# A change to a kernel

A Trainium2 kernel in raw Bass. Each change is traced through the code before it is run; then its result is given, and at the end why.

## The inputs

From the reference program:

~~~python
D_MODEL = 1024
BATCH = 1
SEQ = 256
DEPTH = 2
CTX_LEN = 256
GRID_W = 64
N_MIXERS = 4
Q_BLOCK = 128
ROPE_THETA = 10000.0
NORM_EPS = 1e-6
N_MOD = 9
D_FF = 2816
NEG_INF = -1e30
DA_QK_DIM = 64
DA_HEADS = D_MODEL // (2 * DA_QK_DIM)
DA_V_DIM = 2 * DA_QK_DIM
DA_QKV = 2 * DA_HEADS * 2 * DA_QK_DIM + DA_HEADS * DA_V_DIM
GA_HEAD_DIM = 128
GA_HEADS = D_MODEL // GA_HEAD_DIM
GA_KV_HEADS = 2
MLA_HEADS = 16
MLA_Q_RANK = 256
MLA_KV_RANK = 128
MLA_NOPE_DIM = 64
MLA_ROPE_DIM = 32
MLA_V_DIM = 64
SWA_HEAD_DIM = 64
SWA_HEADS = D_MODEL // SWA_HEAD_DIM
SWA_KV_HEADS = 2
WINDOW = 128
BAND = Q_BLOCK + 2 * WINDOW
DEPTH_2 = 1
HEAD_DIM = 64
DSA_GROUPS = ((128, 1), (512, 4), (2048, 16))
DSA_HEADS_PER_GROUP = 4
DSA_HEADS = DSA_HEADS_PER_GROUP * len(DSA_GROUPS)
MOBA_HEADS = 8
MOBA_BLOCK = 256
MOBA_TOPK = 3
MOBA_Q_CHUNK = 64
D_FF_2 = ((8 * D_MODEL // 3 + 127) // 128) * 128
DSA_WIDTH = DSA_HEADS * HEAD_DIM
MOBA_WIDTH = MOBA_HEADS * HEAD_DIM
EPS = 1e-6
NEG = -1e30
def setup_inputs(seed=0):
    out = dict(first_inputs(seed))
    for name, value in second_inputs(seed + 1).items():
        if name != "x":
            out[name + "_2"] = value
    return out
def setup_inputs(seed=0):
    import zlib
    import numpy as np
    out = dict(_drawn_inputs(seed))
    spreads = {}
    factors = {'da_subln': 4.321,
     'ga_q_norm': 8.0,
     'ga_k_norm': 8.0,
     'norm_ffn1_2': 8.0,
     'norm_mix_2': 8.0,
     'norm_ffn2_2': 23.447,
     'norm_final_2': 8.123}
    for name, (base, spread) in spreads.items():
        noise = np.random.default_rng([zlib.crc32(name.encode()), seed]).standard_normal(out[name].shape)
        drawn = base * np.exp(spread * noise) if base else spread * noise
        out[name] = __import__('jax').numpy.asarray(drawn.astype(out[name].dtype))
    for name, factor in factors.items():
        out[name] = (out[name] * factor).astype(out[name].dtype)
    return out
~~~

## The kernel

This version passes the check below. Parts that the changes do not touch are left out, as marked.

~~~python
import numpy as np
import concourse.bass as bass
import concourse.mybir as mybir
D = 1024
CH = D // 128
CTX, SEQ = 256, 256
TOK = CTX + SEQ
FULL, LAT = slice(0, TOK), slice(CTX, TOK)
DFF = 2816
FCH = DFF // 128
EPS = 1e-6
MASKED = -1e30
# ... lines 13 to 21 left out
GA_HEADS, GA_KV, GA_DIM = 8, 2, 128
# ... lines 23 to 25 left out
LAMBDA_INIT = 0.2
MODS = 9 * CH
ADA_SLOTS = 4
# ... lines 29 to 35 stand in the diff
for _name, _n in (("norm_g", 2 * 6 * CH), ("norm2", 4 * CH), ("subln", 1), ("qnorm", 1), ("knorm", 1),
                  ("slopes", 20), ("lambda", 4 * DA_QK), ("ada_b", 2 * MODS)):
    COL[_name] = _at
# ... lines 39 to 50 left out
def sub_blocks():
# ... lines 52 to 54 left out
    ada, at = {}, ADA_FIRST
# ... lines 56 to 61 left out
    for n, (kind, tok_in, tok_out, layer, part) in enumerate(spec):
# ... lines 63 to 96 left out
LEAD = {"da": 4, "ga": 9}
QUOTA = {"da": [3, 3, 3, 3] + [3, 3, 2] * 8, "ga": [2, 2, 3, 3, 3] + [2] * 7}
FILLS = {"da": [0] * 28 + [1, 1, 2, 2, 1, 1], "ga": [0] * 12 + [2, 2, 1, 1, 1, 1], "b2": [0] * 21 + [3, 3, 3, 3, 3]}
def mixer_plan(kind, t0):
# ... lines 101 to 107 stand in the diff
        for h in range(DA_HEADS):
            items = [item("q", h, 0, FULL, rope=True, par=h % 3), item("k", h, 0, FULL, rope=True, par=h % 3),
                     item("v", h, 0, FULL, par=h % 3)]
            tiles = (2, 0, 3, 1) if h < DA_HEADS - 1 else (2, 3, 0, 1)
            sets.append({"s": h, "items": items, "q": items[:1], "k": items[1:2], "v": items[2:],
                         "units": [{"qt": qt, "keys": TOK if qt >= 2 else CTX, "ocol": qt * 128} for qt in tiles]})
    elif kind == "ga":
# ... lines 115 to 120 left out
        for h in range(GA_HEADS):
            g = h // (GA_HEADS // GA_KV)
            items = [made["q", h]] + [made[w, g] for w in "kv" if h % (GA_HEADS // GA_KV) == 0]
            sets.append({"s": h, "items": items, "q": items[:1], "k": [made["k", g]], "v": [made["v", g]],
                         "units": [{"qt": qt, "keys": TOK, "ocol": qt * 128} for qt in (2, 3)]})
    else:
        for s in range(6):
            ng = 3 if s < 2 else 1
            items = [item(w, s, g, LAT, par=s % 2) for g in range(ng) for w in "qkv"]
# ... lines 130 to 132 left out
    for st in sets:
# ... lines 134 to 138 left out
        if kind == "da" and st["s"] == DA_HEADS - 1:
            st["outs"] = [{"s": st["s"], "tok": LAT, "after": U - 3}, {"s": st["s"], "tok": slice(0, CTX), "after": U - 1}]
        else:
            st["outs"] = [{"s": st["s"], "tok": FULL if kind == "da" else LAT, "after": U - 1}]
    for n, x in enumerate(x for st in sets for x in st["outs"]):
# ... lines 144 to 150 stand in the diff
        entry = [op, x, None]
        if op in ("ss", "rot", "vtr", "T", "oss"):
            entry[2] = turns
            turns += 1
        if op == "rot":
            ropes += 1
            x["rope_n"] = ropes
        if op == "ss":
            norms += 1
            x["norm_n"] = norms
        if op in ("ss", "vtr", "oss"):
            x["turn"] = entry[2]
        if op == "ol":
            heads += 1
        order.append(entry)
# ... lines 166 to 173 left out
    def add_T(u):
        u["blocks"] = [(g, kt) for g in range(len(u["set"]["v"])) for kt in range(u["tiles"])]
        u["turns"] = []
        for a in range(0, len(u["blocks"]), 4):
            u["turns"].append(turns)
# ... lines 179 to 194 stand in the diff
            normed_heads.append(it)
            if it["s"] == DA_HEADS - 1:
                after_scores()
                after_combination()
    def prepare_due():
# ... lines 200 to 210 stand in the diff
        if s >= len(sets):
            return []
        return [(it, k, k + 2) for it in sets[s]["items"] if it["idx"] not in begun for k in range(0, CH, 2)]
    every = sorted((it for st in sets for it in st["items"]), key=lambda it: it["idx"])
# ... lines 215 to 220 stand in the diff
            pending.append(("ss" if it["norm"] else "rot" if it["rope"] else "vtr", it, clock))
    stream = [(it, k, k + 2) for it in every[len(first):] for k in range(0, CH, 2)]
    lead = stream[:LEAD[kind]] if kind != "b2" else parts(0)
    stream = stream[len(lead):]
    for part in lead:
# ... lines 226 to 232 left out
        last = sets[-1]["s"]
# ... lines 234 to 241 left out
    for U in range(len(units) + LAG):
        done = heads
# ... lines 244 to 246 left out
        if u:
            st = u["set"]
# ... lines 249 to 254 left out
        fills = FILLS[kind][U] if not mine else 0
# ... lines 256 to 261 left out
        for part in mine[:third]:
            add_part(part)
        fill(1 if fills > 0 else 0)
        prepare_due()
        if u:
# ... lines 267 to 272 stand in the diff
        fill(1 if fills > 1 else 0)
        prepare_due()
        if old:
# ... lines 276 to 290 left out
        for part in mine[2 * third:]:
# ... lines 292 to 295 left out
    done = len(sets)
# ... lines 297 to 299 left out
def build(nc, A):
    F32, F32R = mybir.dt.float32, mybir.dt.float32r
    ACT, ALU, AX = mybir.ActivationFunctionType, mybir.AluOpType, mybir.AxisListType
    BLOCKS, COLS = sub_blocks()
    N_TILES = len(COLS)
# ... lines 305 to 309 left out
    GU0 = U0 + 2 * CH * TOK * 4
    RING0 = GU0 + 2 * FCH * TOK * 4
    MISC0 = RING0 + 2 * RING * TW * 4
    def region(start):
        at = [start]
        def take(name, shape, dt=F32):
            t = nc.alloc_sbuf_tensor_at(name, [128, *shape], dt, offset=at[0])
            at[0] += (int(np.prod(shape)) * 4 + 31) // 32 * 32
            return t
        return take, at
    take, _ = region(H0)
    h = take("h", [CH, TOK])
    take, _ = region(U0)
    u_hi, u_lo = take("u_hi", [CH, TOK], F32R), take("u_lo", [CH, TOK], F32R)
    take, _ = region(U0)
    y = take("y", [CH, TOK])
    take, _ = region(U0)
    final = take("final", [CH, SEQ])
    take, _ = region(GU0)
    gu_hi, gu_lo = take("gu_hi", [FCH, TOK], F32R), take("gu_lo", [FCH, TOK], F32R)
    take, _ = region(GU0 + 4 * TOK * 4)
    first_a = take("first_a", [7, D])
    take, _ = region(GU0 + FCH * TOK * 4)
    first_b = take("first_b", [9, D])
    take, _ = region(U0)
    sq_first = take("sq_first", [CH, TOK])
    take, _ = region(U0 + CH * TOK * 4)
    lam_t = take("lam_t", [2, DA_QK])
    take, _ = region(GU0 + (FCH - ADA_FREE) * TOK * 4)
    ada_hi = take("ada_hi", [2, D])
    take, _ = region(GU0 + (2 * FCH - ADA_FREE) * TOK * 4)
    ada_lo = take("ada_lo", [2, D])
    take, _ = region(U0 + CH * TOK * 4)
    ada_out = take("ada_out", [ADA_SLOTS, D])
    take, _ = region(GU0)
    v1 = take("v1", [4, TOK])
    take, at = region(GU0)
    q_st, k_st = take("q_st", [1536]), take("k_st", [1536])
    vT = take("vT", [768])
    v_st = take("v_st", [1536])
    prob = take("prob", [2, 1024])
# ... lines 351 to 361 stand in the diff
    mg_hi, mg_lo = take("mg_hi", [CH, SEQ], F32R), take("mg_lo", [CH, SEQ], F32R)
    dist = take("dist", [NDIST])
    sbias = take("sbias", [2, 768])
    assert at[0] <= RING0
    take, _ = region(MIX0 - (2 * SEQ + 2 * 768 + 2 * 768 + 2048) * 4)
    sig_a, sig_b = take("sig_a", [2, SEQ]), take("sig_b", [2, SEQ])
    take, _ = region(RING0)
    w_raw, w_hi = take("w_raw", [RING, TW]), take("w_hi", [RING, TW], F32R)
    take, _ = region(RING0)
    w_lo = take("w_lo", [RING, TW], F32R)
    take, at = region(MISC0)
    tab = take("tab", [NTAB])
    col = take("col", [NCOL])
    mcol = take("mcol", [2, 2 * MODS])
    a_col, g_col = take("a_col", [12, CH]), take("g_col", [12, CH])
    ones = take("ones", [128])
# ... lines 378 to 384 stand in the diff
    small = take("small", [16])
    assert at[0] <= nc.sbuf_usable_end, at[0] - nc.sbuf_usable_end
    psum = nc.alloc_psum_tensor("psum", [128, 8, 512], F32)
# ... lines 388 to 390 left out
    TURN = (3, 7)
    ident, rot = tab[:, 0:128], tab[:, 128:256]
    eps = small[:, 0:1]
    neg_lam = small[:, 1:2]
    sem = nc.alloc_semaphore
    raw_landed = [sem(f"raw_landed{i}") for i in range(RING)]
    ada_landed = [sem(f"ada_landed{i}") for i in range(ADA_SLOTS)]
    hi_ready, lo_ready, tile_used = sem("hi_ready"), sem("lo_ready"), sem("tile_used")
    cond_in, tables_in, consts_in, dist_in = sem("cond_in"), sem("tables_in"), sem("consts_in"), sem("dist_in")
    h_in = [sem("h_low_in"), sem("h_high_in")]
    set_up = sem("set_up")
    silu_c_ready, ada_dot, coefs = sem("silu_c_ready"), sem("ada_dot"), sem("coefs")
    silu_t_ready, scale_step = sem("silu_t_ready"), sem("scale_step")
    scale_in, shift_in = [sem(f"scale_in{c}") for c in range(CH)], [sem(f"shift_in{c}") for c in range(CH)]
    first_sq, first_sum, first_rstd = sem("first_sq"), sem("first_sum"), sem("first_rstd")
    shift_sum, shift_ready = sem("shift_sum"), sem("shift_ready")
    lam_sum, lam_exp, lam_ready, lam_step = sem("lam_sum"), sem("lam_exp"), sem("lam_ready"), sem("lam_step")
    h_ready, hsq_ready, hacc_ready, hss_ready = sem("h_ready"), sem("hsq_ready"), sem("hacc_ready"), sem("hss_ready")
    lat_done = sem("lat_done")
    ln_done, rstd_h_ready, rstd_y_ready = sem("ln_done"), sem("rstd_h_ready"), sem("rstd_y_ready")
    shift_hi, shift_lo, bias_in = sem("shift_hi"), sem("shift_lo"), sem("bias_in")
    full_v, full_hi, full_lo = sem("full_v"), sem("full_hi"), sem("full_lo")
    v1_ready, uhi_ready, ulo_ready = sem("v1_ready"), sem("uhi_ready"), sem("ulo_ready")
    gate_scaled, up_scaled = sem("gate_scaled"), sem("up_scaled")
    silu_ready, g_ready, ghi_ready, gu_ready = sem("silu_ready"), sem("g_ready"), sem("ghi_ready"), sem("gu_ready")
    y_evac, ysq_ready, yacc_ready, yss_ready = sem("y_evac"), sem("ysq_ready"), sem("yacc_ready"), sem("yss_ready")
    sqsum_zero, ymul_ready = sem("sqsum_zero"), sem("ymul_ready")
    out_ready, out_done = sem("out_ready"), sem("out_done")
    MS = {}
    for kind in ("da", "ga", "b2"):
        MS[kind] = {name: sem(f"{kind}_{name}") for name in (
# ... lines 422 to 427 stand in the diff
    def conds(b):
        if b["layer"] is None:
            return [(b["tok"], None)]
        both = [(slice(0, CTX), 2 * b["layer"] + 1), (LAT, 2 * b["layer"])]
# ... lines 432 to 461 left out
        (_, m), = conds({**b, "tok": LAT})
# ... lines 463 to 467 left out
        (_, m), = conds(b)
# ... lines 469 to 484 left out
    def piece_end(b, i):
        j, tok, _ = b["pieces"][i]
        if b["split"] and tok == LAT:
            splits = [x for x in BLOCKS if x["split"] and x["n"] < b["n"]]
            return lat_done, sum(len(tail_of(x, LAT)) for x in splits) + tail_of(b, LAT).index(i) + 1
        parts = len(out_parts(b["kind"]))
# ... lines 491 to 500 left out
    plans = {b["kind"]: mixer_plan(b["kind"], b["t_body"]) for b in BLOCKS if b["kind"] != "ffn"}
    def place_of(it):
        room = TOK if it["tok"] == FULL else 3 * SEQ
        return it["par"] * room + it.get("place", it["g"]) * SEQ
    def item_stage(it):
# ... lines 506 to 523 stand in the diff
            return psum[:, 4:6, 0:u["keys"]]
        n = u["keys"] * len(u["set"]["v"])
        return psum[:, b0:b0 + 2, :].rearrange("p a b -> p (a b)")[:, 0:n]
    def pv_bank(kind, s, tok=LAT):
        if kind == "da" and s == DA_HEADS - 1 and tok != LAT:
            return SUMS
        return 5 if kind == "ga" and s % 2 else PVB
    def turn_freed(S, turn):
        return S[f"turn_free{turn % 2}"], turn // 2 + 1
# ... lines 533 to 544 left out
    def _(sp):
# ... lines 546 to 569 left out
        for b in BLOCKS:
            t0 = b["t_body"]
            if b["kind"] == "ffn":
                first, body, outs = b["ada"]
# ... lines 574 to 592 left out
            elif b["kind"] == "b2":
                load_whole(A["b2_qkv"], t0, 0, RING)
                sp.wait_ge(tile_used, t0)
# ... lines 596 to 610 left out
    def _(pool):
        def rest(t):
            slot, cols = t % RING, COLS[t]
            pool.wait_ge(hi_ready, t + 1)
            step = TW // 4 if any(0 <= t - b["t_body"] < RING + b["raw"] for b in BLOCKS) else cols
            for a in range(0, cols, step):
                w = slice(a, a + step)
                last = pool.tensor_tensor(w_lo[:, slot, w], w_raw[:, slot, w], w_hi[:, slot, w].bitcast(F32), ALU.subtract)
            last.then_inc(lo_ready, 1)
# ... lines 620 to 626 stand in the diff
        scalar = nc.scalar
        def head(t):
            slot, cols = t % RING, COLS[t]
            act.wait_ge(raw_landed[slot], 16 * (t // RING + 1))
            scalar.activation(w_hi[:, slot, 0:cols], w_raw[:, slot, 0:cols], ACT.Copy).then_inc(hi_ready, 1)
# ... lines 632 to 709 left out
        def transition(b, nb):
            t0 = nb["t_body"] if nb["n"] < len(BLOCKS) else N_TILES
            def at(point):
# ... lines 713 to 717 left out
            for p, tok in enumerate(halves(b["tok_out"])):
# ... lines 719 to 731 left out
                if nb["n"] < len(BLOCKS):
                    for c in range(CH if not nb["raw"] else 0):
                        u_high(nb, p, tok, c)
                        if p == 0:
                            at(f"v{c}")
                    heads_to(t0 + 5)
# ... lines 738 to 743 stand in the diff
                if b["raw"]:
                    act.wait_ge(gate_scaled, FCH * b["rn"] + m + 1)
                    if b["shifted"]:
                        act.wait_ge(bias_in, 2 * m + 1)
                    if b["shifted"]:
                        scalar.activation(s_up[:, j, tok], s_up[:, j, tok], ACT.Silu, bias=stat[:, m % 4, 0:1]).then_inc(silu_ready, 1)
                    else:
                        scalar.activation(s_up[:, j, tok], s_up[:, j, tok], ACT.Silu).then_inc(silu_ready, 1)
                else:
# ... lines 753 to 762 stand in the diff
            t_end = b["t_out"] + b["out_tiles"]
            if b["split"]:
                mine = [i for i in range(len(pieces)) if i not in tail_of(b, halves(FULL)[1])]
# ... lines 766 to 780 left out
            if nb.get("shifted"):
                act.wait_ge(ada_dot, dots_before(2 * MODS) + ADA0)
                for x in range(CTX - SHIFT_COLS, CTX):
                    scalar.activation(u_hi[:, :, x:x + 1], shifts_of(nb), ACT.Copy).then_inc(shift_hi, 1)
            for i, (j, tok, _) in enumerate(pieces):
# ... lines 786 to 791 left out
                if b["layer"] is None:
                    if nb.get("raw"):
                        u_high(nb, 0, LAT, j)
                    square(nb, 0, LAT, j)
        def mixer(b):
            kind = b["kind"]
# ... lines 798 to 803 stand in the diff
                tile_done(x["t"])
                if b["raw"] and x["idx"] < RAW_ITEMS:
                    for c in full_chunks(x["idx"]):
                        act.wait_ge(full_v, c + 1)
                        scalar.activation(u_hi[:, c, FULL_U], h[:, c % 4, FULL_U], ACT.Copy).then_inc(full_hi, 1)
                    refill(x["t"])
# ... lines 810 to 815 stand in the diff
                    if x["sq"] >= 2:
                        act.wait_ge(S["turn_ready"], ss_turn[x["sq"] - 2] + 1)
                    ss_turn[x["sq"]] = x["turn"]
                    scalar.activation(dst, src, ACT.Copy)
                    scalar.activation(n_sq[:, x["sq"] % 2, x["tok"]], src, ACT.Square).then_inc(S["proj_evac"], 1)
                else:
# ... lines 822 to 825 left out
                    else:
                        scalar.activation(dst, src, ACT.Copy).then_inc(S["proj_evac"], 1)
                refill(x["t"])
            for op, x, turn in order:
# ... lines 830 to 835 left out
                elif op == "ss":
                    act.wait_ge(S["turn_ready"], turn + 1)
                    if normed:
# ... lines 839 to 844 stand in the diff
                    if U >= 2:
                        act.wait_ge(S["pc_ready"], U - 1)
                    n = x["keys"] * (len(x["set"]["v"]) if kind == "b2" else 1)
                    for m in range(2 if kind == "da" else 1):
                        if kind == "da":
                            src = scores_of(kind, x)[:, m, :]
                        else:
                            src = scores_of(kind, x) if kind == "ga" else sbias[:, U % 2, 0:n]
# ... lines 853 to 855 left out
                elif op == "T":
                    u, a, e = x
                    act.wait_ge(S["turn_ready"], turn + 1)
                    scalar.activation(probT[:, u["U"] % 2, a * 128:e * 128], psum[:, TURN[turn % 2], 0:(e - a) * 128],
                                      ACT.Copy).then_inc(turn_freed(S, turn)[0], 1)
# ... lines 861 to 886 left out
        def gates(b):
            scalar.preload_act_table_set(SIG_SET)
            t0 = b["t_body"] + 30
# ... lines 890 to 908 left out
    def _(dve):
        vec = nc.vector
# ... lines 911 to 928 left out
        def dot(tile, c, q, junk, out, behind=1, bias=0.0):
# ... lines 930 to 963 left out
        def hacc(nb, p, tok, c):
            if c == 0:
                return
            done = (CH - 1) * (nb["np"] + p) + c - 1
# ... lines 968 to 976 left out
        def v_part(nb, p, tok, c, r=None):
# ... lines 978 to 981 left out
        def u_low(nb, p, tok, c):
            (_, m), = conds({**nb, "tok": tok})
            dve.wait_ge(uhi_ready, u_count(nb, p, c))
            if nb["raw"]:
                last = vec.scalar_tensor_tensor(out=u_lo[:, c, tok], in0=h[:, c, tok], scalar=raw_gain(nb, c),
                                                in1=u_hi[:, c, tok].bitcast(F32), op0=ALU.mult, op1=ALU.subtract)
            elif nb["layer"] is None:
                last = vec.tensor_tensor(u_lo[:, c, tok], v1[:, c % 4, tok], u_hi[:, c, tok].bitcast(F32), ALU.subtract)
            else:
                last = vec.scalar_tensor_tensor(out=u_lo[:, c, tok], in0=v1[:, c % 4, tok], scalar=shift_of(nb, m, c),
# ... lines 992 to 1013 left out
        def transition(b, nb):
            def at(point):
# ... lines 1016 to 1049 left out
        def first_norm(b):
            one_more, g = stat[:, 0, :], COL["norm_g"]
            bias = COL["ada_b"] + CH
            vec.tensor_scalar(one_more, col[:, bias:bias + CH], 1.0, None, ALU.add).then_inc(scale_step, 1)
# ... lines 1054 to 1073 left out
            vec.tensor_tensor(small[:, 6:7], small[:, 5:6], small[:, 4:5], ALU.subtract).then_inc(lam_step, 1)
            dve.wait_ge(lam_step, 1)
            vec.tensor_scalar(neg_lam, small[:, 6:7], -LAMBDA_INIT, None, ALU.add).then_inc(lam_ready, 1)
# ... lines 1077 to 1082 stand in the diff
                    ada_tile_in(n, ada_slot(n))
                    ada(ada_tile("body", ada_slot(n)), n, SUMS)
                if body and m == ADA_STEPS - 1:
                    ada_finish(first, first + body)
                if b["raw"]:
# ... lines 1088 to 1090 left out
                    dve.wait_ge(gu_ready, FCH * f + m - 2 + 1 + PAIR0)
# ... lines 1092 to 1099 left out
                    vec.tensor_tensor(up, up, rstd[:, tok], ALU.mult).then_inc(up_scaled, 1)
                    dve.wait_ge(up_scaled, FCH * b["rn"] + m + 1)
                dve.wait_ge(silu_ready, FCH * f + m + 1)
                dve.wait_ge(tile_used, b["t_body"] + 2 * m + 2)
                if b["shifted"]:
                    dve.wait_ge(bias_in, 2 * m + 2)
                    vec.scalar_tensor_tensor(out=s_up[:, j, tok], in0=psum[:, pair_bank(m) + 1, tok], scalar=stat[:, m % 4, 1:2],
                                             in1=s_up[:, j, tok], op0=ALU.add, op1=ALU.mult).then_inc(g_ready, 1)
# ... lines 1108 to 1118 stand in the diff
                nb = BLOCKS[n + 1] if n + 1 < len(BLOCKS) else END
                weight = 1.0 if b["part"] == 1 else 0.5
                for i, (j, _, bank) in enumerate(b["pieces"]):
                    dve.wait_ge(*piece_end(b, i))
                    vec.scalar_tensor_tensor(out=h[:, j, tok], in0=psum[:, bank, tok], scalar=weight,
                                             in1=h[:, j, tok], op0=ALU.mult, op1=ALU.add).then_inc(h_ready, 1)
# ... lines 1125 to 1131 left out
            if n + 1 < len(BLOCKS) and BLOCKS[n + 1]["shifted"]:
                dve.wait_ge(shift_hi, SHIFT_COLS)
                for x in range(CTX - SHIFT_COLS, CTX):
                    vec.tensor_tensor(u_lo[:, :, x:x + 1], shifts_of(BLOCKS[n + 1]), u_hi[:, :, x:x + 1].bitcast(F32),
                                      ALU.subtract).then_inc(shift_lo, 1)
            vec.memset(sqsum[:, tok], 0.0).then_inc(sqsum_zero, 1)
            dve.wait_ge(sqsum_zero, n + 1)
            first, body, outs = b["ada"]
            first += body
            for i, (j, part, _) in enumerate(b["pieces"]):
                if b["split"] and i in tail_of(b, halves(FULL)[1]):
                    continue
                if j < len(outs) and part == FULL:
# ... lines 1145 to 1147 left out
                    if j == len(outs) - 1:
                        ada_finish(first, first + sum(outs))
                piece(b, i)
        def mixer(b):
            kind = b["kind"]
            S = MS[kind]
# ... lines 1154 to 1159 stand in the diff
            def combine(u):
                U = u["U"]
                n = u["keys"] * (len(u["set"]["v"]) if kind == "b2" else 1)
                maps = 2 if kind == "da" else 1
# ... lines 1164 to 1169 left out
                if kind != "da":
                    vec.tensor_scalar(out, prob[:, U % 2, 0:n], stat[:, U % 4, 6:7], None, ALU.mult).then_inc(S["pc_ready"], 1)
# ... lines 1172 to 1176 left out
                vec.scalar_tensor_tensor(out=out, in0=prob[:, U % 2, 512:512 + n], scalar=stat[:, U % 4, 7:8],
                                         in1=prob[:, U % 2, 0:n], op0=ALU.mult, op1=ALU.add).then_inc(S["pc_ready"], 1)
            def evacuate(it):
                dve.wait_ge(tile_used, it["t"] + 1)
                src = psum[:, item_bank(it, n_first), it["tok"]]
                if it["what"] == "q":
                    for rows, q in query_rows(it):
                        last = vec.scalar_tensor_tensor(out=q[rows, :], in0=src[rows, :], scalar=HEAD64 ** -0.5,
# ... lines 1185 to 1187 left out
                    vec.tensor_tensor(item_stage(it), src, rstd[:, it["tok"]], ALU.mult).then_inc(S["proj_evac"], 1)
# ... lines 1189 to 1206 left out
            for op, x, turn in order:
# ... lines 1208 to 1214 left out
                elif op == "ss":
# ... lines 1216 to 1218 left out
                    vec.scalar_tensor_tensor(out=item_stage(x), in0=item_stage(x), scalar=gain, in1=rs[:, x["tok"]],
                                             op0=ALU.mult, op1=ALU.mult).then_inc(S["normed"], 1)
                elif op == "rot":
                    if x["norm"]:
                        dve.wait_ge(S["normed"], x["norm_n"])
# ... lines 1224 to 1233 stand in the diff
                    vec.tensor_copy(v_st[:, place_of(x):place_of(x) + n], psum[:, TURN[turn % 2], 0:n])\
                       .then_inc(turn_freed(S, turn)[0], 1)
                elif op == "C":
                    combine(x)
                elif op == "S":
                    U = x["U"]
                    dve.wait_ge(S["s_ready"], U + 1)
                    maps = 2 if kind == "da" else 1
                    if kind == "b2":
# ... lines 1243 to 1246 left out
                        for g in range(ng):
                            vec.scalar_tensor_tensor(out=sbias[:, U % 2, g * n:g * n + n], in0=dist[:, d0 + g * n:d0 + g * n + n],
                                                     scalar=slope_col(kind, x, g), in1=scores_of(kind, x)[:, g * n:g * n + n],
                                                     op0=ALU.mult, op1=ALU.add).then_inc(S["biased"], 1)
# ... lines 1251 to 1253 left out
                        src = sbias[:, U % 2, 0:ng * n]
                    else:
                        src = scores_of(kind, x)
                    vec.tensor_reduce(stat[:, U % 4, 0:maps], src, AX.X, ALU.max, negate=True).then_inc(S["max_part"], 1)
# ... lines 1258 to 1263 left out
                elif op == "O":
# ... lines 1265 to 1277 left out
                    else:
                        for j in range(2):
                            p = slice(64 * j, 64 * j + 64)
                            last = vec.tensor_tensor(y_lo[p, s, :], psum[p, PVB, 256 * j:256 * j + 256],
# ... lines 1282 to 1293 left out
        def gates(b):
            t0 = b["t_body"] + 30
# ... lines 1296 to 1323 left out
    def _(pe):
        mm = nc.tensor.matmul
        pe.wait_ge(set_up, 2)
        def blocks(slot, out, moving, ks, first=0, start=True, stop=True, ready=None, rest_ready=None):
# ... lines 1328 to 1338 left out
        def split(t):
            pe.wait_ge(lo_ready, t + 1)
            return t % RING
# ... lines 1342 to 1355 left out
        def h_sum(nb, p, tok=None):
# ... lines 1357 to 1373 left out
        def first_phase(b, tiles, extra=()):
            before = BLOCKS[b["n"] - 1] if b["n"] else None
            split = before is not None and before["split"]
            parts = halves(b["tok"])
# ... lines 1378 to 1387 left out
                    full = [i for i, (_, _, tok) in enumerate(tiles) if tok == b["tok"]]
                    return len(tiles) - n if n == full[-1] else 1
                return 0
            def done(last, count):
# ... lines 1392 to 1430 left out
            full = [(n, t, bank) for n, (t, bank, tok) in enumerate(tiles) if tok == b["tok"]]
# ... lines 1432 to 1472 left out
        def ffn_body(b):
            tok, t0 = b["tok"], b["t_body"]
# ... lines 1475 to 1492 left out
        def output(b):
            n = b["n"]
            parts = out_parts(b["kind"])
# ... lines 1496 to 1509 left out
            for i, (j, tok, bank) in enumerate(b["pieces"]):
# ... lines 1511 to 1517 left out
                for p, (k0, k1) in enumerate(parts):
# ... lines 1519 to 1523 left out
                    else:
                        slot, at = split(t), k0
                        for hook, run in ((y_hook, lambda: y_sum(b, 0)), (h_hook, lambda: h_sum(BLOCKS[n + 1], 0))):
                            if hook and i in late and hook[0] == late.index(i) and k0 < hook[1] < k1:
                                blocks(slot, psum[:, bank, tok], moving(tok), range(at, hook[1]), first=at - k0,
                                       start=at == 0, stop=False)
                                at = hook[1]
                                run()
                        if b["kind"] == "da" and i == 0:
                            blocks(slot, psum[:, bank, tok], moving(tok), range(0, 4), stop=False, ready=ready)
                            at = 4
# ... lines 1535 to 1537 left out
                    if not (b["split"] and tok == LAT):
                        last.then_inc(tile_used, 1)
                    elif ends:
                        last.then_inc(lat_done, 1)
        def mixer(b):
# ... lines 1543 to 1553 stand in the diff
            def turn_wait(turn):
                if turn == 0:
                    pe.wait_ge(S["proj_evac"], 2)
                if turn >= 2:
                    pe.wait_ge(*turn_freed(S, turn - 2))
            for op, x, turn in order:
                if op == "first":
                    first_phase(b, [(it["t"], item_bank(it, n_first), it["tok"]) for it in x])
                elif op == "proj":
                    x, k0, k1 = x
                    if x["idx"] >= n_first + 2 and k0 == 0:
                        pe.wait_ge(S["proj_evac"], x["idx"] - 1)
# ... lines 1566 to 1588 left out
                elif op == "vtr":
                    pe.wait_ge(S["proj_evac"], x["idx"] + 1)
                    turn_wait(turn)
                    src = item_stage(x)
# ... lines 1593 to 1596 left out
                elif op == "S":
                    U, st, n = x["U"], x["set"], x["keys"]
# ... lines 1599 to 1610 left out
                    out = scores_of(kind, x)
                    if kind == "ga":
                        q = latents(st["q"][0])[:, x["qt"] * 128 - CTX:x["qt"] * 128 - CTX + 128]
# ... lines 1614 to 1623 stand in the diff
                            q0, k0 = place_of(st["q"][g]) + x["qt"] * 128, place_of(st["k"][g])
                            last = mm(out[:, g * n:g * n + n], queries[:, q0:q0 + 128], k_st[:, k0:k0 + n],
                                      start=True, stop=True)
                    last.then_inc(S["s_ready"], 1)
                elif op == "T":
                    u, a, e = x
                    pe.wait_ge(S["pc_ready"], u["U"] + 1)
                    turn_wait(turn)
# ... lines 1632 to 1635 left out
                elif op == "PV":
                    st, U = x["set"], x["U"]
                    done = x["turns"] + [it["turn"] for it in st["v"]]
                    for bank in range(2):
                        if any(n % 2 == bank for n in done):
                            pe.wait_ge(*turn_freed(S, max(n for n in done if n % 2 == bank)))
                    if U == st["first_unit"] and st["s"]:
                        if kind == "ga":
                            if st["s"] > 1:
                                pe.wait_ge(S["olo_ready"], st["s"] - 1)
                        elif kind == "da":
                            pe.wait_ge(S["o_evac"], st["s"])
# ... lines 1648 to 1655 left out
                elif op == "early":
                    d, k0, k1 = x
# ... lines 1658 to 1675 left out
        def oss(entry):
            _, x, turn = entry
# ... lines 1678 to 1681 left out
        def gates(b):
            t0 = b["t_body"] + 30
# ... lines 1684 to 1724 left out
def _tables():
    f32 = np.float32
    ident = np.eye(128, dtype=f32)
    rot = np.zeros((128, 128), f32)
# ... lines 1729 to 1731 left out
    def rope(dim):
# ... lines 1733 to 1746 left out
    parts = []
    for qt in range(2):
        parts += [d[qt * 128:qt * 128 + 128, 0:128 * (qt + 1)] for d in dsa]
    for qt in range(2):
# ... lines 1751 to 1756 left out
def kernel(**inputs):
    import concourse.bacc as bacc
    from concourse.bass_utils import run_bass_kernel_spmd
    I = {k: np.asarray(v) for k, v in inputs.items()}
# ... lines 1761 to 1781 left out
    ga = _tiles(I["ga_w_in"][0])
# ... lines 1783 to 1800 left out
~~~

## The check

Each version is built for the chip and then run in the instruction-level simulator with its race detector on. The run must end, and the outputs must be finite and agree with the reference within bounds. A version can fail by a data race, a semaphore race, a deadlock, NaN or inf, wrong values, a read of memory that it has not written, or a refusal by the build. The simulator fills memory that was never written with NaN and refuses most reads of bytes that still belong to an earlier tile.

## Change 1, to the kernel above

~~~diff
--- before.py
+++ after.py
@@ -29,7 +29,7 @@
 ADA_FIRST = 2 * CH
 ADA_FREE = 4
 ADA_STEPS = 22 - ADA_FREE
-ADA_PLAN = {0: (28, (4, 4, 3, 3, 3, 3)), 2: (28, (4, 4, 3, 3, 3, 3)), 3: (32, ())}
+ADA_PLAN = {0: (32, (3, 3, 3, 3, 2, 2)), 2: (32, (3, 3, 3, 3, 2, 2)), 3: (32, ())}
 ADA_LATENT = MODS + 5 * CH
 COL = {}
 _at = 0
@@ -101,7 +101,7 @@
     sets, t, idx, U = [], t0, 0, 0
     def item(what, s, g, tok, **more):
         nonlocal t, idx
-        it = {"what": what, "s": s, "g": g, "tok": tok, "t": t, "idx": idx, "norm": False, "rope": False, **more}
+        it = {"kind": kind, "what": what, "s": s, "g": g, "tok": tok, "t": t, "idx": idx, "norm": False, "rope": False, **more}
         t, idx = t + 1, idx + 1
         return it
     if kind == "da":
@@ -144,7 +144,11 @@
         x["n"] = n
     for n, it in enumerate(sorted((it for st in sets for it in st["items"] if it["norm"]), key=lambda it: it["idx"])):
         it["sq"] = n
+    for st in sets:
+        for it in st["items"]:
+            it["last_unit"] = st["last_unit"]
     order, turns, ropes, norms, clock, pending = [], 0, 0, 0, 0, []
+    unsplit, splits, scored, newest = [], 0, -1, t0
     heads = done = 0
     def add(op, x):
         nonlocal turns, ropes, norms, heads
@@ -179,16 +183,27 @@
             add("T", (u, a, min(a + 4, len(u["blocks"]))))
         u["turn"] = turns - 1
     def add_part(part):
-        nonlocal clock
+        nonlocal clock, newest
         add("proj", part)
         clock += 1
         it, _, k1 = part
+        newest = max(newest, it["t"])
         if k1 == CH:
             if it["norm"] or it["rope"] or it["what"] == "v":
                 pending.append(("ss" if it["norm"] else "rot" if it["rope"] else "vtr", it, clock + (1 if it["norm"] else 2)))
+    def split(it):
+        nonlocal splits
+        splits += 1
+        it["split_n"], it["behind"] = splits, newest + 1
+        add("split", it)
+    def split_due():
+        while unsplit and unsplit[0][1] <= clock and scored >= 4 * unsplit[0][0]["s"] - 5:
+            split(unsplit.pop(0)[0])
     def prepare(n):
         op, it, _ = pending.pop(n)
         add(op, it)
+        if op == "rot" and kind == "da":
+            unsplit.append((it, clock + 1))
         if op == "ss":
             pending.append(("rot", it, clock + 2))
         if op == "oss":
@@ -200,11 +215,14 @@
         for n, (_, _, due) in enumerate(pending):
             if due <= clock:
                 prepare(n)
-                return
+                break
+        split_due()
     def prepare_all(of):
         while True:
             n = next((n for n, (_, it, _) in enumerate(pending) if any(it is o for o in of)), None)
             if n is None:
+                while any(it is o for it, _ in unsplit for o in of):
+                    split(unsplit.pop(0)[0])
                 return
             prepare(n)
     def parts(s):
@@ -215,6 +233,7 @@
     first = every[:3 if kind == "ga" else 4]
     begun = set(it["idx"] for it in first)
     add("first", first)
+    newest = max(it["t"] for it in first)
     clock += 16
     for it in first:
         if it["norm"] or it["rope"] or it["what"] == "v":
@@ -267,6 +286,7 @@
             if U == st["first_unit"]:
                 prepare_all(st["q"] + st["k"])
             add("S", u)
+            scored = U
             after_scores()
         for part in mine[third:2 * third]:
             add_part(part)
@@ -351,11 +371,27 @@
     pcomb = take("pcomb", [2, 768])
     probT = take("probT", [2, 768])
     rope_a, rope_b = take("rope_a", [SEQ]), take("rope_b", [SEQ])
-    MIX0 = at[0]
+    MIX0 = at[0] + SEQ * 4
+    take, at = region(GU0)
+    qa, ka, kb = (take(name, [2, 2, TOK], F32R) for name in ("qa", "ka", "kb"))
+    da_v_st = take("da_v_st", [3 * TOK])
+    da_prob = take("da_prob", [2, 1024])
+    da_pcomb = take("da_pcomb", [2, TOK])
+    da_vT = take("da_vT", [TOK])
+    assert at[0] <= MIX0
+    take, at = region(MIX0)
     o_hi, o_lo = take("o_hi", [CH, TOK], F32R), take("o_lo", [CH, TOK], F32R)
     o_raw, o_sq, rs = take("o_raw", [TOK]), take("o_sq", [TOK]), take("rs", [TOK])
+    after_heads = at[0]
     n_sq = take("n_sq", [2, TOK])
     assert at[0] <= RING0
+    take, at = region(after_heads)
+    da_probT = take("da_probT", [2, TOK])
+    da_k = take("da_k", [TOK])
+    assert at[0] <= RING0
+    v_stored = {"da": da_v_st, "ga": v_st, "b2": v_st}
+    v_raw = {"da": da_vT, "ga": vT, "b2": vT}
+    probs = {"da": (da_prob, da_pcomb, da_probT), "ga": (prob, pcomb, probT), "b2": (prob, pcomb, probT)}
     take, at = region(MIX0 - 2 * SEQ * 4)
     q_odd = take("q_odd", [1536])
     y_hi, y_lo = take("y_hi", [6, SEQ], F32R), take("y_lo", [6, SEQ], F32R)
@@ -378,7 +414,7 @@
     rstd = take("rstd", [TOK])
     sqsum = rstd
     sq = take("sq", [2, TOK])
-    s_up = sq
+    s_up = da_q = sq
     ada_sum = take("ada_sum", [2, 2])
     silu_c, silu_t = take("silu_c", [2, D]), take("silu_t", [CH, 2])
     stat = take("stat", [4, 8])
@@ -422,6 +458,7 @@
             "proj_evac", "turn_ready", "turn_free0", "turn_free1", "rs_ready", "normed", "qk_ready", "s_ready", "biased",
             "max_part", "max_ready", "exp_done", "recip", "comb_part", "pc_ready", "pv_ready", "osq_ready",
             "o_evac", "on_ready", "ohi_ready", "olo_ready")}
+    split_hi, split_lo = sem("split_hi"), sem("split_lo")
     sig_ready, gate_part, gate_sum, mhi_ready, merged_ready = (sem("sig_ready"), sem("gate_part"), sem("gate_sum"),
                                                                sem("mhi_ready"), sem("merged_ready"))
     PAIR0, ADA0 = 2, 2
@@ -506,18 +543,27 @@
         n = width(it["tok"])
         if it["what"] == "v":
             off = it["g"] * SEQ
-            return vT[:, off:off + n]
+            return v_raw[it["kind"]][:, off:off + n]
+        if it["kind"] == "da":
+            return da_q[:, it["s"] % 2, :] if it["what"] == "q" else da_k[:, :]
         off = place_of(it)
         return (q_st if it["what"] == "q" else k_st)[:, off:off + n]
     def query_rows(it):
         off, n = place_of(it), width(it["tok"])
         return [(slice(64 * j, 64 * j + 64), q[:, off:off + n]) for j, q in enumerate((q_st, q_odd))]
+    def map_rows(m):
+        return slice(64 * m, 64 * m + 64)
+    def room_user(it):
+        n = it["s"] - (2 if it["what"] == "q" else 1)
+        return next((x for op, x, _ in plans["da"][0] if op == "split" and x["what"] == it["what"] and x["s"] == n), None)
     def latents(it):
+        if it["kind"] == "da":
+            return item_stage(it)[:, LAT]
         off = place_of(it) + width(it["tok"]) - SEQ
         return (q_st if it["what"] == "q" else k_st)[:, off:off + SEQ]
     def v_tile(it, kt):
         off = place_of(it) + kt * 128
-        return v_st[:, off:off + 128]
+        return v_stored[it["kind"]][:, off:off + 128]
     def scores_of(kind, u):
         b0 = 4 + 2 * (u["U"] % 2)
         if kind == "da":
@@ -620,7 +666,25 @@
         def rests(t, end):
             for n in range(t, end):
                 rest(n)
-        rests(0, N_TILES)
+        def split_rest(x):
+            pool.wait_ge(split_hi, x["split_n"])
+            if x["split_n"] == 1:
+                for m in range(2):
+                    pool.memset(kb[map_rows(1 - m), :, m, :], 0.0)
+            room, src = x["s"] % 2, item_stage(x)
+            for m in range(2):
+                own, across = map_rows(m), map_rows(1 - m)
+                if x["what"] == "q":
+                    last = pool.tensor_tensor(qa[across, room, m, :], src[own, :], qa[own, room, m, :].bitcast(F32), ALU.subtract)
+                else:
+                    last = pool.tensor_tensor(kb[own, room, m, :], src[own, :], ka[own, room, m, :].bitcast(F32), ALU.subtract)
+            last.then_inc(split_lo, 1)
+        done = 0
+        for x in (x for op, x, _ in plans["da"][0] if op == "split"):
+            rests(done, x["behind"] + 1)
+            done = x["behind"] + 1
+            split_rest(x)
+        rests(done, N_TILES)
     @block.scalar
     def _(act):
         logs = [0]
@@ -738,6 +802,9 @@
         def ffn_body(b):
             tok, f, t0 = b["tok"], b["f"], b["t_body"]
             scalar.preload_act_table_set(SILU_SET)
+            def gu_high(m):
+                act.wait_ge(g_ready, FCH * f + m + 1 + PAIR0)
+                scalar.activation(gu_hi[:, m, tok], s_up[:, m % 2, tok], ACT.Copy).then_inc(ghi_ready, 1)
             for m in range(FCH):
                 gate, up, j = t0 + 2 * m, t0 + 2 * m + 1, m % 2
                 tile_done(gate)
@@ -753,10 +820,13 @@
                     act.wait_ge(gu_ready, FCH * f + m + 1)
                     scalar.activation(s_up[:, j, tok], psum[:, pair_bank(m), tok], ACT.Silu).then_inc(silu_ready, 1)
                 refill(gate)
+                if m:
+                    gu_high(m - 1)
                 tile_done(up)
                 refill(up)
                 if b["raw"] and m == 0:
                     heads_to(t0 + 7)
+            gu_high(FCH - 1)
             scalar.preload_act_table_set(EXP_SET)
         def output(b):
             parts, pieces = out_parts(b["kind"]), b["pieces"]
@@ -798,6 +868,7 @@
             S = MS[kind]
             order, _, n_first = plans[kind]
             scale = {"da": DA_QK ** -0.5, "ga": GA_DIM ** -0.5, "b2": 1.0}[kind]
+            prob, pcomb, probT = probs[kind]
             normed, last_oss = 0, None
             ss_turn = {}
             def evacuate(x):
@@ -810,6 +881,8 @@
                     return
                 if b["raw"] and x["idx"] == RAW_ITEMS:
                     act.wait_ge(S["proj_evac"], RAW_ITEMS)
+                if kind == "da" and x["what"] != "v" and room_user(x):
+                    act.wait_ge(split_lo, room_user(x)["split_n"])
                 src = psum[:, item_bank(x, n_first), x["tok"]]
                 dst = item_stage(x)
                 if x["norm"]:
@@ -839,6 +912,19 @@
                         act.wait_ge(S["normed"], normed)
                     normed += 1
                     rstd_of(rs[:, x["tok"]], psum[:, TURN[turn % 2], x["tok"]], 1.0 / GA_DIM, S["rs_ready"], turn_freed(S, turn))
+                elif op == "split":
+                    act.wait_ge(S["qk_ready"], x["rope_n"])
+                    if x["s"] >= 2:
+                        act.wait_ge(S["s_ready"], 4 * (x["s"] - 1))
+                    room, src = x["s"] % 2, item_stage(x)
+                    for m in range(2):
+                        own, across = map_rows(m), map_rows(1 - m)
+                        if x["what"] == "q":
+                            last = scalar.activation(qa[own, room, m, :], src[own, :], ACT.Copy)
+                        else:
+                            scalar.activation(ka[own, room, m, :], src[own, :], ACT.Copy)
+                            last = scalar.activation(ka[across, room, m, :], src[own, :], ACT.Copy)
+                    last.then_inc(split_hi, 1)
                 elif op == "S":
                     U = x["U"]
                     act.wait_ge(S["max_ready"], U + 1)
@@ -1077,6 +1163,10 @@
         def ffn_body(b):
             tok, f = b["tok"], b["f"]
             first, body, _ = b["ada"]
+            def gu_low(m):
+                dve.wait_ge(ghi_ready, FCH * f + m + 1)
+                vec.tensor_tensor(gu_lo[:, m, tok], s_up[:, m % 2, tok], gu_hi[:, m, tok].bitcast(F32), ALU.subtract)\
+                   .then_inc(gu_ready, 1)
             for m in range(FCH):
                 j = m % 2
                 for n in ada_of_step(first, body, m):
@@ -1108,11 +1198,9 @@
                 else:
                     vec.tensor_tensor(s_up[:, j, tok], s_up[:, j, tok], psum[:, pair_bank(m) + 1, tok], ALU.mult)\
                        .then_inc(g_ready, 1)
-                dve.wait_ge(g_ready, FCH * f + m + 1 + PAIR0)
-                vec.tensor_copy(gu_hi[:, m, tok], s_up[:, j, tok]).then_inc(ghi_ready, 1)
-                dve.wait_ge(ghi_ready, FCH * f + m + 1)
-                vec.tensor_tensor(gu_lo[:, m, tok], s_up[:, j, tok], gu_hi[:, m, tok].bitcast(F32), ALU.subtract)\
-                   .then_inc(gu_ready, 1)
+                if m:
+                    gu_low(m - 1)
+            gu_low(FCH - 1)
         def output(b):
             n, tok = b["n"], b["tok_out"]
             if b["layer"] is None:
@@ -1154,6 +1242,8 @@
             order, _, n_first = plans[kind]
             scale = {"da": DA_QK ** -0.5, "ga": GA_DIM ** -0.5, "b2": 1.0}[kind]
             cos, sin = (tab[:, TAB[f"{kind}_{w}"]:TAB[f"{kind}_{w}"] + SEQ] if kind != "b2" else None for w in ("cos", "sin"))
+            prob, pcomb, probT = probs[kind]
+            v_st = v_stored[kind]
             t_turn = {}
             n_rs = 0
             biased = 0
@@ -1224,10 +1314,11 @@
                     dve.wait_ge(S["turn_ready"], turn + 1)
                     if x["rope_n"] > 1:
                         dve.wait_ge(S["qk_ready"], x["rope_n"] - 1)
-                    vec.tensor_tensor(rope_a[:, :], latents(x), cos, ALU.mult)
-                    vec.tensor_tensor(rope_b[:, :], psum[:, TURN[turn % 2], 0:SEQ], sin, ALU.mult).then_inc(turn_freed(S, turn)[0], 1)
+                    part, other_part = (latents(x), rstd[:, 0:SEQ]) if kind == "da" else (rope_a[:, :], rope_b[:, :])
+                    vec.tensor_tensor(part, latents(x), cos, ALU.mult)
+                    vec.tensor_tensor(other_part, psum[:, TURN[turn % 2], 0:SEQ], sin, ALU.mult).then_inc(turn_freed(S, turn)[0], 1)
                     dve.wait_ge(*turn_freed(S, turn))
-                    vec.tensor_tensor(latents(x), rope_a[:, :], rope_b[:, :], ALU.add).then_inc(S["qk_ready"], 1)
+                    vec.tensor_tensor(latents(x), part, other_part, ALU.add).then_inc(S["qk_ready"], 1)
                 elif op == "vtr":
                     dve.wait_ge(S["turn_ready"], turn + 1)
                     n = width(x["tok"])
@@ -1543,11 +1634,14 @@
             kind = b["kind"]
             S = MS[kind]
             order, n_items, n_first = plans[kind]
+            prob, pcomb, probT = probs[kind]
             biased = 0
             pe.wait_ge(tables_in, 16)
             freed = {}
             def item_ready(it):
-                if it["rope"]:
+                if kind == "da":
+                    pe.wait_ge(split_lo, it["split_n"])
+                elif it["rope"]:
                     pe.wait_ge(S["qk_ready"], it["rope_n"])
                 else:
                     pe.wait_ge(S["proj_evac"], it["idx"] + 1)
@@ -1614,10 +1708,11 @@
                         k0 = place_of(st["k"][0])
                         last = mm(out, q, k_st[:, k0:k0 + n], start=True, stop=True)
                     elif kind == "da":
+                        room, q0 = st["s"] % 2, x["qt"] * 128
                         for m in range(2):
-                            rows = slice(64 * m, 64 * m + 64)
-                            q0, k0 = place_of(st["q"][0]) + x["qt"] * 128, place_of(st["k"][0])
-                            last = mm(out[:, m, :], q_st[rows, q0:q0 + 128], k_st[rows, k0:k0 + n], start=True, stop=True)
+                            query = qa[:, room, m, q0:q0 + 128]
+                            mm(out[:, m, :], query, ka[:, room, m, 0:n], start=True, stop=False)
+                            last = mm(out[:, m, :], query, kb[:, room, m, 0:n], start=False, stop=True)
                     else:
                         queries = (q_st, q_odd)[x["j"]]
                         for g in range(len(st["v"])):
~~~

### Trace

1. Hunks in order.
- `ADA_PLAN`: body and output shares change.
- `item` gains `"kind"`.
- `last_unit` is set. `unsplit`, `splits`, `scored` and `newest` are plan state.
- `split`, `split_due`, `prepare` and `prepare_all` place a new "split" op.
- SBUF: `MIX0` moves by SEQ*4. `qa`, `ka`, `kb`, `da_v_st`, `da_prob`, `da_pcomb`, `da_vT`, `da_probT` and `da_k` are new; `da_q` aliases `sq`.
- Semaphores `split_hi` and `split_lo`; helpers `item_stage`, `room_user`, `latents`, `v_tile`.
- Pool: `split_rest` is woven between the `rest` calls.
- ACT: `gu_high`, a wait in `evacuate`, the split op. DVE: `gu_low`, rope scratch in `rstd`.
- PE: `item_ready`, and two matmuls per map.

2. Ada counts. Old 28+20=48, new 32+(3+3+3+3+2+2)=48, and the last entry is 32. 16+48+48+32=144=2*MODS. A body of 32 already occurs in entry 3. The totals agree.

3. FFN ring. At ACT trip m, silu(m) in the plain block waits `gu_ready >= FCH*f+m+1`. With PAIR0=2 that is the increment of `gu_low(m-2)`, which DVE issues in trip m-1 after g(m-1). `gu_low(m-2)` needs `gu_high(m-2)`, issued by ACT in trip m-1 after silu(m-1). For m=2: ACT silu(1), gu_high(0); DVE g(1), gu_low(0); then silu(2). The last trip is closed by `gu_high(FCH - 1)` and `gu_low(FCH - 1)`. In the raw block DVE waits `FCH*f+m-2+1+PAIR0`, again gu_low(m-2), already issued. No cycle. s_up[j] is rewritten only after gu_low(m-2), which follows gu_high(m-2). The first gu_hi[18] write, over `ada_hi`, waits for g_ready from DVE, after DVE's body ada work.

4. Space, in words from GU0. Old MIX0: 3072+768+1536+2048+1536+1536+512=11008; new 11264. The da set: 6144+1536+2048+1024+512=11264, equal to MIX0. o_hi and o_lo end at 19456, three TOK rows at 20992, n_sq at 22016. da_probT ends at 22016 and da_k at 22528; RING0 is 2*22*512=22528, so it fits exactly. The b2 region: 10752+1536+3072+4096=19456, plus NDIST, plus 1536. NDIST is not printed; the printed dsa parts take 384+768=1152, and 1536 in all would end exactly at 22528. The printed lines show no overflow.

5. `sig_a` now starts at 11264-5632=5632 while prob spans 5376 to 7424. sig_b ends at 6656 and so touches prob[1]. Is the last odd unit's prob still being read? ACT's "T" for the last unit waits `turn_ready`, and PE raises that only after `pc_ready`, which follows combine's reads. ACT reaches the gates after its order loop. Ordered.

6. Mathematics of the split. For map m, qa own rows hold q_hi and across rows q_lo; ka holds k_hi in both halves; kb holds k_lo in own rows and zero across. The sum is q_hi*k_hi + q_lo*k_hi + q_hi*k_lo. The memset writes `kb[map_rows(1 - m), :, m, :]` for both rooms, so every kb byte is written before the first read. Later k splits touch own rows only. start=True is followed by start=False in the same bank; m picks another bank.

7. Legality. Pool's inputs both start on `own`, so no two inputs lie in different quadrants; the operands are in SBUF. The output starts 64 partitions away. The Trainium skill's GPSIMD page says each core works on its own 16 partitions for ordinary ops and shows no shifted output, so this stays a risk. No printed rule refuses it.

8. Does a "k" evacuation wait for a split that ACT issues later? `room_user` gives k(s-1) and q(s-2). After `first`, clock=16. The lead is k1's four parts. If each is followed by prepare_due (the body of that loop is left out), clock 17 gives rot q0, 18 rot k0 and split q0, 19 vtr v0 and split k0, and k1 is evacuated at the fourth part. Split k0 comes first. Middle: k3 ends at part 24 (U=8); k2 ends at part 12, its split is due near part 15 with scored>=3, at U=4. k4 ends at part 36 (U=12); k3's split comes by U=9. Last: k7 ends at part 72, near U=25; k6's split needs scored>=19. All precede.

9. `s_ready` at the split: `4*(s-1)` increments need U up to 4s-5, exactly the `scored` test. A forced split in prepare_all happens at U=4s with scored=4s-1. This protects qa, ka and kb room s%2, since s-2 ends at U=4s-5. Pool writes after split_hi, so it inherits that wait.

10. Pool order. Before a split Pool finishes tiles to newest+1. Heads for those come from transition's `heads_to(t0+5)` and the refills after evacuation, whose lengths are not printed. The split itself depends on rot and S ops earlier in the order, which need tiles no later than newest. Tiles from newest+2 belong to later PE work. No cycle is visible.

11. In-place rope. DVE waits turn_ready before overwriting `latents(x)`, so PE has read it. The norm's users of `rstd[:, 0:SEQ]` at da's entry end before the context half's u exists and hence before any rope. The raw evacuation that reads rstd uses query_rows, a b2 form. The add waits for turn_free, raised by the second product, whose completion follows the first on the FIFO engine. Next rope waits qk_ready.

12. Reuse of da_q and da_k. An evacuation over q(s-2) or k(s-1) waits split_lo, after ACT's and Pool's reads and the rope. Entry to the block: sq's old readers feed the norm, then u, then tile_used. Later sq writers follow PE's scores, which waited split_lo. v items keep par*TOK in 3*TOK, and pcomb's 512 columns suffice.

13. DMA of the next ada tiles over words 20480 to 22528 has its waits in omitted lines. The same slots' `ada_hi` already overlaid the old probT, read until the last PV, so the new tenants need no later point if the slots share a wait.

14. Weighing: the riskiest new access is the single `da_k` room, closed by `act.wait_ge(split_lo, room_user(x)["split_n"])` with the order of step 8. Residual risk lies in exact space, the omitted lead loop and Pool's shifted output. No followed path reaches a fault, so a pass is forecast.

Verdict before the run: it passes the check (chance of passing: 77 in 100).

### Result

The version was refused by the build.

~~~text
AssertionError: memset: ap has dtype dt.float32r, which MEMSET cannot write (the compiler back end fails NEFF generation with NCC_IXCG864, an ISA check); memset a float32 bitcast of the access pattern instead, ap.bitcast(dt.float32), which fills it with the constant's float32 bits (a float32r matmul truncates the low 12 mantissa bits of whatever the tile holds)
  line 1892, in kernel: build(nc, A)
  line 656, in build: @block.gpsimd
  line 686, in _: split_rest(x)
  line 673, in split_rest: pool.memset(kb[map_rows(1 - m), :, m, :], 0.0)
~~~

## Trying a fix

The build refuses `pool.memset(kb[map_rows(1 - m), :, m, :], 0.0)` in `split_rest`, at line 673, reached from `split_rest(x)` at line 686: a MEMSET cannot write an access pattern of dtype float32r. The change takes `qa`, `ka` and `kb` with `F32R`, and the new memset names `kb` without a cast. Step 6 followed which bytes the memset fills but not the dtype it fills them through. A repair can write the same zeros through a float32 view. The tile itself has to stay float32r, because both score matmuls read it beside float32r queries, so the bitcast belongs on the memset's operand and not in the `take` line. Zero has the same bits in both types and loses nothing by truncation. The only other printed memset, on `sqsum`, writes `rstd`, which is taken as float32. The copies and subtractions into `qa`, `ka` and `kb` are of kinds the kernel already uses on float32r tiles.

~~~diff
--- before.py
+++ after.py
@@ -671,5 +671,5 @@
             if x["split_n"] == 1:
                 for m in range(2):
-                    pool.memset(kb[map_rows(1 - m), :, m, :], 0.0)
+                    pool.memset(kb[map_rows(1 - m), :, m, :].bitcast(F32), 0.0)
             room, src = x["s"] % 2, item_stage(x)
             for m in range(2):
~~~

The bitcast gives the memset a float32 operand over the same bytes, the form the message asks for, and `.bitcast(F32)` already stands on sliced float32r tiles. No count, address or order changes. The risks are faults that the refusal hid: a checker that wants float32r matmul inputs written as float32r, Pool's outputs that start 64 partitions from their inputs, and a race in a left-out line. The build stopped in Pool's block, so later blocks are untested. Chance of passing: 66 in 100.

The patched version failed with a data race.

~~~text
RaceCondition: Serialization hazard (Pool instruction with Q7 core 4 writing SBUF partitions 64-79 then Pool instruction with Q7 core 0 writing SBUF partitions 64-79): the earlier instruction is Pool instruction #115 and engine Pool is only synchronized with Pool instructions through #111 when the current instruction issues; two Q7 cores both reading, or both writing, the same 16 SBUF partitions at the same time can corrupt data and hang the Pool engine (seen on trn2 hardware). Make the Pool engine wait for the earlier instruction's completion before it issues the current one.
Earlier instruction:
I-1648 :  PL TensorTensor out=[dt.float32r@w_lo_99_set+1792:[[6144, 128], [1, 256]]] in=[dt.float32@w_raw_97_set+1792:[[6144, 128], [1, 256]], dt.float32@w_hi_98_set+1792:[[6144, 128], [1, 256]]] op=AluOpType.subtract  update:S[lo_ready]++1
Current instruction:
[cut]
~~~

### A second try, on top of the first

The first fault is gone: the kernel builds, and a race that the refusal hid now shows. Pool instruction #115, the last subtraction of a `rest`, which raises `lo_ready`, spans 128 partitions, so Q7 core 4 writes 64-79. The next one has core 0 writing 64-79, with Pool synchronized only through #111. Its text is cut; likely it is the first memset of `split_rest`, on `map_rows(1)`. Cores are counted from the operand's start partition, so every operand on rows 64-127 uses cores 0-3. The call `split_rest(x)` between `rests` calls set this off, and the `rest` after a split meets it in reverse. Both borders need a completion wait. Inside and between splits none is needed: every half-height operand gives 16k and 64+16k to core k. Waits in the weaving loop cover every printed crossing.

~~~diff
--- before.py
+++ after.py
@@ -684,5 +684,7 @@
             rests(done, x["behind"] + 1)
             done = x["behind"] + 1
+            pool.wait_ge(lo_ready, done)
             split_rest(x)
+            pool.wait_ge(split_lo, x["split_n"])
         rests(done, N_TILES)
     @block.scalar
~~~

Before a split, `done` rests have each raised `lo_ready` once, so the wait covers the last full-height write. After it, `split_lo` at `split_n` covers the split before any full-height `rest`. Both counts come from Pool work already issued, and later increments follow the waits, so neither a cycle nor a semaphore race arises from them. The count rests on no left-out line raising `lo_ready`. Hidden races elsewhere and wrong values remain the larger risk. Chance of passing: 73 in 100.

The patched version passed the check.

With a wait at both borders the patched version passes the check, though it was not run on a chip. The message reported only the border before a split; that the border after one also needs a wait follows from the rule, and no run tested it alone. The waits give up overlap between Pool's cores there. The `split_lo` wait is surplus where another split follows directly. That no left-out line raises `lo_ready`, and that the current instruction is the first memset, are assumptions which the printed text does not settle. The first try's "both score matmuls read it" is false: per map, only the second reads `kb`.

## Why change 1 failed

The first rule is the build's, taken from its message, which names an ISA check of the back end: a MEMSET may not write through a float32r access pattern. The printed lines before the change kept clear of it, since their float32r tiles are written by `tensor_tensor`, `scalar_tensor_tensor`, `tensor_copy` and `scalar.activation`, and their one printed memset has a float32 target.

The second rule was hidden by the refusal. Two Pool instructions in flight must not have different Q7 cores reading, or different cores writing, the same 16 partitions. The Trainium skill's GPSIMD page says that consecutive Pool instructions are no barrier between the cores: a core starts the next instruction once its own share is done. A core's share is counted from the operand's start partition, so queue order does not separate a full-height operand from one that starts at partition 64.

Before the change the printed Pool subtractions all ran over full-height tiles, which gave each group of partitions to one core. The new loop puts the half-height instructions of `split_rest`, some of whose operands start at partition 64, between them.

On a chip. The build refuses this version, so no program exists and nothing reaches a chip.

The trace in hindsight. The forecast was wrong at step 7. It checked Pool's `tensor_tensor` inputs and partitions and stopped at "No printed rule refuses it", without taking up the memset's output dtype. The code gave a warning: `kb` is F32R, while the memset printed elsewhere, `vec.memset(sqsum[:, tok], 0.0)`, writes an F32 tile.

Step 7 also took the page's 16 partitions per core as fixed and looked for risk only in the shifted output. The patched version keeps that output and passes. The fault lay between neighbours in the queue, a full-height `rest` and a half-height instruction that starts at partition 64. Step 10 says that Pool finishes the tiles up to newest+1 before a split. The code only issues their subtractions first, and no wait made Pool hold the split until they had completed. The step did not ask which core serves which partitions either.

Step 6 credits every `kb` byte to the memset; it covers only the rows `map_rows(1 - m)`, and the own rows come from the k splits. The conclusion, that each byte is written before it is read, still holds.

Step 7 says of Pool's output that it starts 64 partitions away. That holds only for the "q" split, which writes `qa[across, room, m, :]`; the "k" split writes `kb[own, room, m, :]`, on the partitions of its inputs.

To carry over. When a change adds a memset on a tile declared float32r, check the dtype of the access pattern that the memset writes, separately from who writes the bytes and when. When it puts Pool instructions with another start partition between existing ones, work out which Q7 core serves each 16 partitions in each instruction. Where different cores would both read, or both write, the same 16 partitions, look for a wait that shows the earlier instruction complete, whether or not the two are neighbours in the queue.
